# A change to a kernel

A Trainium2 kernel in raw Bass. Each change is traced through the code before it is run; then its result is given, and at the end why.

## The inputs

From the reference program:

~~~python
D_MODEL = 1024
BATCH = 1
SEQ = 512
DEPTH = 2
N_MEM = 256
NORM_EPS = 1e-6
ROPE_THETA = 500000.0
HEAD_DIM = 64
ROT_DIM = HEAD_DIM // 4
BLOCK = 128
LRU_WIDTH = D_MODEL
LRU_HEADS = 4
LRU_HEAD_DIM = LRU_WIDTH // LRU_HEADS
CONV_WIDTH = 4
LRU_C = 8.0
B_HEADS = 8
B_WIDTH = B_HEADS * HEAD_DIM
DILATED_PATTERN = ((128, 1), (512, 4), (2048, 16))
C_HEADS = 16
C_KV_HEADS = 2
C_WINDOW = 128
C_Q_WIDTH = C_HEADS * HEAD_DIM
C_KV_WIDTH = C_KV_HEADS * HEAD_DIM
C_QKV = C_Q_WIDTH + 2 * C_KV_WIDTH
XA_HEADS = 4
XA_HEAD_DIM = 128
XA_WIDTH = XA_HEADS * XA_HEAD_DIM
D_FF = -(-8 * D_MODEL // (3 * 256)) * 256
AB_IN = 2 * LRU_WIDTH + 3 * B_WIDTH
AB_SPLITS = (LRU_WIDTH, 2 * LRU_WIDTH, 2 * LRU_WIDTH + B_WIDTH, 2 * LRU_WIDTH + 2 * B_WIDTH)
AB_OUT = LRU_WIDTH + B_WIDTH
N_EVEN = (DEPTH + 1) // 2
N_ODD = DEPTH // 2
NEG = -1e30
kernel_name = "hybrid_rglru_dilated_swa_sink_block"
~~~

The reference program's inputs, by name, type and shape:

~~~text
x: float32 [1, 512, 1024]
mem: float32 [1, 256, 1024]
mix_norm: float32 [2, 1024]
ab_w_in: float32 [1, 1024, 3584]
lru_conv_w: float32 [1, 4, 1024]
lru_conv_b: float32 [1, 1024]
lru_wa: float32 [1, 4, 256, 256]
lru_ba: float32 [1, 4, 256]
lru_wx: float32 [1, 4, 256, 256]
lru_bx: float32 [1, 4, 256]
lru_lambda: float32 [1, 1024]
ab_w_out: float32 [1, 1536, 1024]
c_w_qkv: float32 [1, 1024, 1280]
c_b_qkv: float32 [1, 1280]
c_sinks: float32 [1, 16]
c_w_out: float32 [1, 1024, 1024]
c_b_out: float32 [1, 1024]
xa_norm: float32 [2, 1024]
xa_mem_norm: float32 [2, 1024]
xa_wq: float32 [2, 1024, 512]
xa_wkv: float32 [2, 1024, 1024]
xa_wo: float32 [2, 512, 1024]
ffn_norm: float32 [2, 1024]
ffn_w_gate_up: float32 [2, 1024, 5632]
ffn_w_down: float32 [2, 2816, 1024]
final_norm: float32 [1024]
~~~

## The kernel

This version passes the check below. Parts that the changes do not touch are left out, as marked.

~~~python
import concourse.bass as bass
from concourse import mybir
from contextlib import ExitStack
F32 = mybir.dt.float32
F32R = mybir.dt.float32r
ALU = mybir.AluOpType
ACT = mybir.ActivationFunctionType
AX = mybir.AxisListType
P = 128
T = 512
D = 1024
DB = D // P
TB = T // P
M = 256
MB = M // P
LRU_HEADS = 4
B_HEADS = 8
C_HEADS = 16
HD = 64
XH = 4
D_FF = 2816
# ... lines 22 to 25 left out
BANK = 512
SLOTS = 4
CHUNK = (12, 10)
# ... lines 29 to 69 left out
def xattn_plan():
    return dict(scores=[(i, 0, M, M * i) for i in range(TB)], reduces=[(0, TB, M)], probs=[(M * i, M) for i in range(TB)],
                turns=[(M * i + P * j, BANK * j + P * i) for j in range(MB) for i in range(TB)],
                t_width=MB * BANK, values=[(j, BANK * j, 0, T, j == 0) for j in range(MB)], width=TB * M)
# ... lines 74 to 87 left out
def trunk(nc, x, mem, w_in, w_gates, w_out0, w_qkv, w_out1, xa_wq, xa_wkv, xa_wo, w_gate_up, w_down,
          vectors, gains, mask0, mask1, rope_cos, rope_sin, identity, out):
    ctx = ExitStack()
    with ctx:
        base = 16512
        top = [base]
        def at(name, shape, dt, offset):
            return nc.alloc_sbuf_tensor_at(name, shape, dt, offset=offset)
# ... lines 96 to 100 left out
        z_raw, z_wh = zone(SLOTS * 4096), zone(SLOTS * 4096)
        z_fh, z_fl = zone(4 * CHUNK[0] * T), zone(4 * CHUNK[0] * T)
        z_x, z_y = zone(4 * DB * T), zone(4 * DB * T)
        z_q, z_k, z_v = zone(8192), zone(8192), zone(8192)
        z_mk, z_mv = zone(4096), zone(4096)
# ... lines 106 to 116 left out
        mem_hi = [at("mem_hi0", [P, DB, M], F32R, z_y), f_hi[:, 8:12, :].rearrange("p a (b n) -> p (a b) n", n=M)]
        mem_lo = [at("mem_lo0", [P, DB, M], F32R, z_y + 8192), f_lo[:, 8:12, :].rearrange("p a (b n) -> p (a b) n", n=M)]
        xc = at("xc", [P, DB, T], F32, z_x)
        q1 = at("q1", [P, DB, T], F32, z_x)
# ... lines 121 to 123 left out
        rope1 = [at(f"rope1_{i}", [P, T], F32, z_y + 4096 + 2048 * i) for i in range(2)]
        mem_x1 = at("mem_x1", [P, DB, M], F32, z_y + 8192)
        mem_x0 = at("mem_x0", [P, DB, M], F32, z_v)
# ... lines 127 to 132 stand in the diff
        m1 = at("m1", [P, 2 * TB * P], F32, z_k + 4096)
        rope0 = [at(f"rope0_{i}", [P, T], F32, z_fh + 2048 * (8 + i)) for i in range(2)]
        pack0 = [at(f"pack0_{i}", [P, T], F32, o) for i, o in enumerate((z_fh + 2048 * 11, z_fl + 2048 * 8))]
        m0 = at("m0", [P, TB * P], F32, z_fl + 2048 * 11)
        v0 = at("v0", [P, TB, 512], F32, z_v)
        k1_in = at("k1_in", [P, T], F32, z_v)
        v1_t = at("v1_t", [P, T], F32, z_v + 2048)
        v1 = at("v1", [P, TB, P], F32, z_v + 4096)
        mk = at("mk", [P, XH, M], F32, z_mk)
        mv = at("mv", [P, MB, 512], F32, z_mv)
        gate_i = at("gate_i", [P, 2, T], F32, z_mk)
        lru_d = at("lru_d", [P, 4, T], F32, z_mk)
        y_in = at("y_in", [P, 2, T], F32, z_mv)
        gain = at("gain", [P, D], F32, z_x)
        row_sq = at("row_sq", [P, 2 * TB, BANK], F32, z_zh)
        y_out = at("y_out", [P, TB, D], F32, z_zl)
        sq = at("sq", [P, 2, T], F32, z_const)
        acc = at("acc", [P, T], F32, z_const + 4096)
        rstd = at("rstd", [P, T], F32, z_const + 6144)
        ident = at("ident", [P, P], F32, z_const + 8192)
# ... lines 153 to 155 left out
        small = at("small", [P, 8 * 8], F32, z_small)
# ... lines 157 to 165 left out
        ps = ctx.enter_context(nc.psum_tensor("ps", [P, 8, BANK], F32))
        flat = ps[:, :, :].rearrange("p b n -> p (b n)")
        def bank(group, m):
            return (group % 2) * 4 + m
        def sem(name):
            return ctx.enter_context(nc.semaphore(name))
        def v(name, m=0, n=1):
            return vec[:, COL[name] + m:COL[name] + m + n]
        s_ident, s_vec, s_rope, s_mask = [sem(n) for n in ("s_ident", "s_vec", "s_rope", "s_mask")]
# ... lines 175 to 207 left out
        s_qkv1, s_qkv1b, s_q1_done = sem("s_qkv1"), sem("s_qkv1_biased"), sem("s_q1_done")
        s_pack, s_spread = [sem(f"s_pack{i}") for i in range(3)], [sem(f"s_spread{i}") for i in range(3)]
        s_rot = sem("s_packs_rotated")
# ... lines 211 to 217 stand in the diff
        ATTN = {}
        for name in ("xattn0", "xattn1"):
            a = dict(name=name, heads=XH, **xattn_plan())
            a["bank"] = lambda i, g=GROUP0[name]: (i + 4 * (g % 2)) % 8
# ... lines 222 to 229 stand in the diff
            ATTN[name] = a
        mx = dict(name="mixer", **mixer_plan())
        mx_bank = lambda i, g=GROUP0["mixer"]: (i + 4 * (g % 2)) % 8
        mx["s_banks"], mx["k_banks"] = [mx_bank(0), mx_bank(1)], [mx_bank(2), mx_bank(3)]
        mx["t_banks"], mx["o_banks"] = [mx_bank(4), mx_bank(5)], [mx_bank(6), mx_bank(7)]
        wide = 4 * mx["width"]
        early = [z_fh, z_fh + wide, z_fh + 2 * wide, z_fl]
        mx["prob"] = [at(f"prob_mixer{n}", [P, mx["width"]], F32, o)
                      for n, o in enumerate(early + early[:2] + [z_zh + 4 * wide, z_zh + 5 * wide])]
        early = [z_fl + wide, z_fl + 2 * wide]
        mx["prob_t"] = [at(f"prob_t_mixer{n}", [P, mx["width"]], F32, o)
                        for n, o in enumerate(early + early + [z_zh + wide * i for i in range(4)])]
        assert 3 * wide <= 4 * DB * T and z_zh + 6 * wide <= z_raw
# ... lines 243 to 256 left out
        wn = dict(name="window", **window_plan())
# ... lines 258 to 262 left out
        homes = early + [z_zh + wide * (n % 6) for n in range(C_HEADS - 6)]
        wn["prob"] = [at(f"prob_window{n}", [P, wn["width"]], F32, o) for n, o in enumerate(homes)]
        homes = [z_q, z_q + wide, z_mv]
# ... lines 266 to 287 left out
        def _(sp):
            def load_x(i):
                src = x[2 * P * i:2 * P * (i + 1), :].rearrange("(a p) n -> p a n", p=P)
                sp.dma_start(h[:, 2 * i:2 * i + 2, :], src).then_inc(s_x[i], 16)
            seen = [0]
            def unit(u, parts):
# ... lines 294 to 297 left out
                for lo, hi, src in parts:
                    sp.dma_start(raw[:, u_static % SLOTS, :, lo:hi], src).then_inc(s_raw[u_static % SLOTS], 32 // len(parts))
# ... lines 300 to 351 left out
            for i in range(Y_UNITS):
                src = w_in[4 * P * (i % 2):4 * P * (i % 2 + 1), D + 256 * (i // 2):D + 256 * (i // 2) + 256]
                src = src.rearrange("(a p) n -> p a n", p=P)
# ... lines 355 to 357 left out
            for l in (0, 1):
                if l:
# ... lines 360 to 362 left out
                    for j in range(2):
                        src = w_qkv[4 * P * j:4 * P * (j + 1), D:D + 256].rearrange("(a p) n -> p a n", p=P)
                        unit(UNIT0["qkv_kv"] + j, [(0, 256, src[:, 0:2, :]), (256, 512, src[:, 2:4, :])])
                    for i in range(Q_UNITS):
                        src = w_qkv[4 * P * (i % 2):4 * P * (i % 2 + 1), 512 + 256 * (i // 2):512 + 256 * (i // 2) + 256]
                        src = src.rearrange("(a p) n -> p a n", p=P)
# ... lines 369 to 378 left out
                if l == 0:
                    sp.wait_ge(ATTN["xattn0"]["s_filler"], MB)
                    sp.dma_start(mem_x1[:], mem.rearrange("(a p) n -> p a n", p=P)).then_inc(s_mem, 16)
                else:
                    sp.wait_ge(ATTN["xattn1"]["s_filler"], MB)
                    sp.dma_start(gain[:], gains).then_inc(s_vec, 16)
# ... lines 385 to 387 left out
            for t in range(TB):
                for half in range(2):
                    c = slice(half * BANK, (half + 1) * BANK)
                    sp.wait_ge(s_fin_o[half], t + 1)
# ... lines 392 to 394 left out
        def _(pool):
# ... lines 396 to 420 left out
            def high_part(u, slot):
                pool.wait_ge(s_raw[slot], (u - slot + SLOTS) * (32 // SLOTS))
                pool.sem_inc(s_begun, 1)
                pool.tensor_scalar(w_hi[:, slot], raw[:, slot], 1.0, 1.0, ALU.mult, ALU.mult).then_inc(s_hi, 1)
# ... lines 425 to 479 left out
        def _(pe):
# ... lines 481 to 487 left out
            def group(g_static, g, u0_static, u0, units, rhs, done, n=T, before=None, hook=None, first=0, last=None,
                      attention_told=False, only=False, hook_at=None):
                for j in range(first, units if last is None else last):
# ... lines 491 to 497 left out
                    half = (u0_static + j) % SLOTS
# ... lines 499 to 534 left out
            def ahead(name, units, rhs, done, ready, told=True):
                g0, u0 = GROUP0[name], UNIT0[name]
                return lambda j: group(g0, g0, u0, u0, units, rhs, done, before=ready, first=j, last=j + 1,
                                       attention_told=told)
            def norm_sum(norm, g):
# ... lines 540 to 547 left out
                pe.matmul(ps[:, bank(g, 3), :], ones[:], acc[:], start=True, stop=True).then_inc(s_sum, 1)
            def memory_sum(norm, g):
                pe.wait_ge(s_ms, 5)
                pe.wait_ge(s_free[g % 2], free_needed(g))
                pe.matmul(ps[:, bank(g, 2), 0:M], ones[:], mem_rstd[:], start=True, stop=True)
                for t in range(MB):
                    ins = pe.matmul(ps[:, bank(g, 3), t:t + 1], mem_rstd[:, t * P:(t + 1) * P], ones[:, 0:1],
                                    start=True, stop=True)
                ins.then_inc(s_mem_sum, 1)
            def z(k):
                return z_hi[:, k, :], z_lo[:, k, :]
            def f(k):
# ... lines 560 to 578 stand in the diff
                    if n >= 1:
                        pe.wait_ge(a["s_pt"], 2 * n)
                    t0 = a["bank"](4) * BANK
                    for src, dst in a["turns"]:
                        ins = pe.transpose(flat[:, t0 + dst:t0 + dst + P], a["prob"][n % 3][:, src:src + P], ident[:])
                        if n == 2 and (src, dst) == a["turns"][0]:
                            ins.then_inc(s_used, 1)
# ... lines 586 to 599 stand in the diff
                pe.wait_ge(s_free[(g + 1) % 2], free_needed(g + 1))
                fill(0)
                scores(2)
                fill(1)
# ... lines 604 to 615 stand in the diff
            def memory_keys(l, units, halves=(0, 1)):
                a, u0 = (mx, UNIT0["mixer"] + Y_UNITS) if l == 0 else (wn, UNIT0["window"] + Q_UNITS)
                for j in units:
                    pe.wait_ge(s_ml, DB * l + 2 * j + 2)
                    pe.wait_ge(s_lo, u0 + j + 1)
                    half = (u0 + j) % SLOTS
                    for m in [2 * e + i for e in halves for i in range(2)]:
                        o = ps[:, a["k_banks"][m // 2], (m % 2) * M:(m % 2 + 1) * M]
                        for kk in range(2):
                            k = 2 * j + kk
                            mh, ml = mem_hi[l][:, k, :], mem_lo[l][:, k, :]
                            whi, wlo = w_hi[:, half, kk, P * m:P * (m + 1)], w_lo[:, half, kk, P * m:P * (m + 1)]
                            ins = pe.matmul(o, whi, mh, start=k == 0 and m % 2 == 0, stop=False, skip_group_check=True)
                            if m == 0 and kk == 0:
                                ins.then_inc(s_used, 1)
                            pe.matmul(o, whi, ml, start=False, stop=False, skip_group_check=True)
# ... lines 632 to 643 stand in the diff
                        mh, ml = mem_h[:, k, t * P:(t + 1) * P], mem_l[:, k, t * P:(t + 1) * P]
                        ins = pe.matmul(o, mh, w_hi[:, half, kk, :], start=k == 0, stop=False)
                        if j and t == 0 and kk == 0:
                            ins.then_inc(s_used, 1)
                        pe.matmul(o, mh, w_lo[:, half, kk, :], start=False, stop=False)
                        ins = pe.matmul(o, ml, w_hi[:, half, kk, :], start=False, stop=k == DB - 1)
                    if j == 3:
                        ins.then_inc(a["s_filler"], 1)
# ... lines 652 to 698 left out
            def mixer_turns(p, e, c):
# ... lines 700 to 711 left out
                ins.then_inc(mx["s_turned"], 1)
# ... lines 713 to 764 left out
            for l in (0, 1):
                if l:
# ... lines 767 to 770 left out
                    for j in range(2):
                        pe.wait_ge(s_lo, u0 + j + 1)
                        half = (u0 + j) % SLOTS
# ... lines 774 to 781 left out
                    def window_scores(p, c):
# ... lines 783 to 785 left out
                        x_ = 2 * p + c
                        if x_:
                            pe.wait_ge(wn["s_max"], 2 * x_)
# ... lines 789 to 797 left out
                    def window_turns(p, e, c):
# ... lines 799 to 809 left out
                        ins.then_inc(wn["s_turned"], 1)
# ... lines 811 to 912 left out
                    out1_unit(3)
                    stage("out1", 4, f, s_done["out1"], out1[4], first=4)
# ... lines 915 to 923 stand in the diff
                          norm=f"ffn{l}" if c == 0 else None)
                    tiles = D_FF // P * l + sum(CHUNK[:c])
                    if (l, c) != (1, 1):
                        stage(f"down{l}{c}", CHUNK[c] // 2, f, s_done[f"down{l}{c}"],
                              ready=lambda k: pe.wait_ge(s_ff_lo, tiles + k + 1))
            last_g, last_u, last_units = GROUP0["down11"], UNIT0["down11"], CHUNK[1] // 2
            def turn_residual(half):
                pe.wait_ge(s_free[(last_g + half) % 2], free_needed(last_g + half))
                for t in range(TB):
                    for m in range(4):
                        pe.matmul(ps[:, bank(last_g + half, t), P * m:P * (m + 1)], h[:, 4 * half + m, P * t:P * (t + 1)],
                                  ident[:], start=m == 0, stop=False, is_transpose=True, skip_group_check=True)
            def rows_of_unit(half, j, t):
# ... lines 937 to 950 left out
                if j == last_units - 1:
                    ins.then_inc(s_rows[half], 1)
# ... lines 953 to 964 left out
        def _(dve):
# ... lines 966 to 968 left out
            def low_part(u, u_static):
                slot = u_static % SLOTS
                dve.wait_ge(s_hi, u + 1)
                dve.tensor_tensor(w_lo[:, slot], raw[:, slot], w_hi[:, slot].bitcast(F32), ALU.subtract).then_inc(s_lo, 1)
# ... lines 973 to 976 left out
            def residual(norm, done, bias=None, group0=0, norm_next=True, units=()):
                turn = split_turns(*units) if done else {}
                def low(m):
                    dve.wait_ge(s_zh, NORM[norm] * DB + m + 1)
                    dve.scalar_tensor_tensor(z_lo[:, m, :], h[:, m, :], v(f"g_{norm}", m), z_hi[:, m, :].bitcast(F32),
                                             ALU.mult, ALU.subtract).then_inc(s_zl, 1)
# ... lines 983 to 1035 left out
            def memory_one_over_rms():
                dve.wait_ge(s_ms, 7)
                link(dve.reciprocal(mem_rstd[:], mem_rstd[:]))
                link(dve.reciprocal(small[:, 0:2], small[:, 2:4]))
            def memory_low(l, tiles=range(DB)):
                for m in tiles:
                    dve.wait_ge(s_mh, DB * l + m + 1)
                    dve.scalar_tensor_tensor(mem_lo[l][:, m, :], (mem_x0, mem_x1)[l][:, m, :], v(f"g_mem{l}", m),
                                             mem_hi[l][:, m, :].bitcast(F32), ALU.mult, ALU.subtract).then_inc(s_ml, 1)
            def keys_scaled(a):
                for n in range(XH):
# ... lines 1047 to 1062 stand in the diff
                    dve.wait_ge(a["s_scores"], n + 1)
                    s0 = BANK * (a["bank"](0) + 2 * (n % 2))
                    (c, k, w), = a["reduces"]
                    link(dve.tensor_reduce(st[:, 0, 0:TB], flat[:, s0 + c:s0 + c + k * w].rearrange("p (k w) -> p k w", w=w),
                                           AX.X, ALU.max, negate=True))
                    dve.tensor_scalar(st[:, 1, 0:TB], st[:, 0, 0:TB], a["scale"], None, ALU.mult).then_inc(a["s_max"], 1)
                def denominator(n):
                    st = stat[:, n % 3]
# ... lines 1071 to 1082 stand in the diff
                denominator(1)
                maxima(2)
                low_to(u0 + 4)
                turned(0)
# ... lines 1087 to 1100 stand in the diff
                output(a, 3, 3)
                dve.wait_ge(a["s_o_lo"], XH)
                dve.nop().then_inc(s_free[(GROUP0[a["name"]] + 1) % 2], 4)
# ... lines 1104 to 1107 left out
            lam, S = v("lam", 0, DB), [small[:, 8 * i:8 * i + 8] for i in range(8)]
            link(dve.scalar_tensor_tensor(S[1], lam, -1.0, lam, ALU.mult, ALU.max))
            link(dve.tensor_scalar(S[1], S[1], -1.0, None, ALU.mult))
# ... lines 1111 to 1125 left out
            def conv_low(m):
                dve.wait_ge(s_xch, m + 1)
                dve.tensor_tensor(f_lo[:, m, :], xc[:, m, :], f_hi[:, m, :].bitcast(F32), ALU.subtract).then_inc(s_xcl, 1)
# ... lines 1129 to 1148 left out
            def gated(m):
                dve.wait_ge(s_gate, m + 1)
                dve.tensor_tensor(xc[:, m, :], gate_i[:, m % 2, :], xc[:, m, :], ALU.mult).then_inc(s_gx, 1)
            def softplus():
# ... lines 1153 to 1165 left out
                dve.tensor_scalar(S[6], S[6], -LRU_C, None, ALU.mult).then_inc(s_sp, 1)
# ... lines 1167 to 1176 left out
            def decay(m):
                dve.wait_ge(s_at, m + 1)
                dve.scalar_tensor_tensor(lru_r[:, m, :], lru_d[:, m % 4, :], 1.0, lru_r[:, m, :], ALU.add,
                                         ALU.mult).then_inc(s_lq, 1)
# ... lines 1181 to 1184 left out
            def y_tile(m):
# ... lines 1186 to 1188 left out
                dve.tensor_tensor(y_in[:, m % 2, :], ps[:, mx["k_banks"][m % 2], :], rstd[:], ALU.mult).then_inc(s_y, 1)
            def rec(m):
                dve.wait_ge(s_yg, m + 1)
                dve.tensor_tensor(xc[:, m, :], xc[:, m, :], y_in[:, m % 2, :], ALU.mult).then_inc(s_rec, 1)
            def rec_low(m):
                dve.wait_ge(s_rech, m + 1)
                dve.tensor_tensor(f_lo[:, m, :], xc[:, m, :], f_hi[:, m, :].bitcast(F32), ALU.subtract).then_inc(s_recl, 1)
# ... lines 1196 to 1213 left out
            def mixer_maxima(s):
                p, c = divmod(s, 3)
                if p == 2 and c == 0:
                    dve.wait_ge(mx["s_turned"], 6)
# ... lines 1218 to 1229 left out
            def mixer_copied(p, e, c):
                n = 2 * p + e
                dve.wait_ge(mx["s_turned"], 3 * n + c + 1)
# ... lines 1233 to 1235 left out
                dve.tensor_copy(mx["prob_t"][n][:, c0:c0 + w],
                                ps[:, mx["t_banks"][(3 * n + c) % 2], 0:w]).then_inc(mx["s_pt_dve"], 1)
            for s in range(STEPS + 6):
# ... lines 1239 to 1249 left out
                if s == STEPS:
                    keys_scaled(mx)
                    dve.wait_ge(mx["s_filled"], XH)
# ... lines 1253 to 1269 left out
            for l in (0, 1):
                if l:
# ... lines 1272 to 1283 left out
                    def window_maxima(p, c):
                        st = stat0[:, p % 3]
                        if c == 0 and p >= 6:
                            dve.wait_ge(wn["s_turned"], 4 * (p - 2))
# ... lines 1288 to 1302 left out
                    def window_copied(p, e):
                        n = 2 * p + e
                        dve.wait_ge(wn["s_turned"], 2 * n + 1)
# ... lines 1306 to 1308 left out
                        dve.tensor_copy(wn["prob_t"][n][:, 0:w], ps[:, wn["t_banks"][0], 0:w]).then_inc(wn["s_pt_dve"], 1)
# ... lines 1310 to 1375 left out
                    dve.wait_ge(wn["s_filled"], XH)
# ... lines 1377 to 1385 left out
                    output(wn, 5, 5)
                    output(wn, 6, 6)
# ... lines 1388 to 1390 left out
                    output(wn, 7, 7)
                    low_to(wn_unit + 13)
                    low_to(wn_unit + 14)
                    dve.wait_ge(wn["s_o_lo"], PAIRS)
                    dve.nop().then_inc(s_free[(GROUP0["window"] + 1) % 2], 4)
# ... lines 1396 to 1405 stand in the diff
                for c in range(2):
                    g0 = GROUP0[f"up{l}{c}"]
# ... lines 1408 to 1410 left out
                    def ff_group(i, s, g_static):
                        n = n0 + 2 * i + s
                        b0 = (g_static % 2) * 4
                        def low_next(r):
                            low_part(up0 + 6 + r + 4 * s + 8 * i, up0 + 6 + r + 4 * s)
                        for p in range(2):
                            dve.wait_ge(s_ff, 4 * n + p + 1)
                            dve.tensor_tensor(ff_g[:, p, :], ps[:, b0 + p, :], rstd[:], ALU.mult).then_inc(s_ff_gate, 1)
                        low_next(0)
                        for p in range(2):
                            dve.wait_ge(s_ff, 4 * n + p + 3)
                            dve.tensor_tensor(ff_u[:, p, :], ps[:, b0 + 2 + p, :], rstd[:], ALU.mult).then_inc(s_ff_up, 1)
# ... lines 1423 to 1426 left out
                        for p in range(2):
                            dve.wait_ge(s_ff_silu, 2 * n + p + 1)
                            dve.tensor_tensor(ff_u[:, p, :], ff_g[:, p, :], ff_u[:, p, :], ALU.mult).then_inc(s_ff_prod, 1)
                        for p in range(2):
                            tile = bass.ds(4 * i + (2 * s + p), 1)
                            dve.wait_ge(s_ff_hi, 2 * n + p + 1)
                            dve.tensor_tensor(f_lo[:, tile, :], ff_u[:, p:p + 1, :], f_hi[:, tile, :].bitcast(F32),
                                              ALU.subtract).then_inc(s_ff_lo, 1)
# ... lines 1435 to 1452 left out
            for t in range(TB):
                dve.wait_ge(s_sq, len(NORMS) * DB + t + 1)
                dve.tensor_tensor(y_out[:, t, 0:BANK], ps[:, bank(last_g, t), :], gain[:, 0:BANK], ALU.mult).then_inc(s_gained, 1)
            low_to(last_u + 8)
            dve.tensor_scalar(small[:, 8:12], small[:, 0:4], 1.0 / D, EPS, ALU.mult, ALU.add).then_inc(s_mean, 1)
            low_to(last_u + 10)
            for t in range(TB):
                dve.wait_ge(s_rms, len(NORMS) + t + 1)
                dve.reciprocal(small[:, 16 + t:17 + t], small[:, 12 + t:13 + t]).then_inc(s_rstd, 1)
                dve.wait_ge(s_rstd, len(NORMS) + t + 1)
                dve.scalar_tensor_tensor(y_out[:, t, BANK:], ps[:, bank(last_g + 1, t), :], small[:, 16 + t:17 + t],
                                         gain[:, BANK:], ALU.mult, ALU.mult).then_inc(s_fin_o[1], 1)
        @block.scalar
        def _(act):
            def residual(norm):
# ... lines 1468 to 1483 left out
                if norm == "mix0":
                    act.wait_ge(s_tok_sum, 1)
                    act.activation(rms_tok[:, 0:TB], ps[:, bank(GROUP0["in_x"] + 1, 2), 0:TB], ACT.Sqrt, bias=v("eps"),
                                   scale=1.0 / D).then_inc(s_tok_rms, 1)
                act.activation(sq[:, 0, :], ps[:, rms_bank[norm], :], ACT.Sqrt, bias=v("eps"),
                               scale=1.0 / D).then_inc(s_rms, 1)
# ... lines 1490 to 1498 left out
            def memory_root():
                act.wait_ge(s_mem_sum, 1)
                b = bank(GROUP0["gates"], 2)
                act.activation(mem_rstd[:], ps[:, b, 0:M], ACT.Sqrt, bias=v("eps"), scale=1.0 / D).then_inc(s_ms, 1)
                act.activation(small[:, 2:4], ps[:, b + 1, 0:MB], ACT.Sqrt, bias=v("eps"), scale=1.0 / D).then_inc(s_ms, 1)
# ... lines 1504 to 1506 left out
                    act.activation(mem_hi[l][:, m, :], (mem_x0, mem_x1)[l][:, m, :], ACT.Identity,
                                   scale=v(f"g_mem{l}", m)).then_inc(s_mh, 1)
# ... lines 1509 to 1515 stand in the diff
                    if n >= 3:
                        act.wait_ge(a["s_turned"], n - 2)
                    s0 = BANK * (a["bank"](0) + 2 * (n % 2))
                    for i, (c, w) in enumerate(a["probs"]):
                        ins = act.activation(a["prob"][n % 3][:, c:c + w], flat[:, s0 + c:s0 + c + w], ACT.Exp,
                                             bias=st[:, 1, i:i + 1], scale=a["scale"], accum_out=st[:, 2, i:i + 1])
                    ins.then_inc(a["s_exp"], 1)
                    act.wait_ge(a["s_exp"], n + 1)
                    act.nop().then_inc(a["s_read"], 1)
                def turned(n):
# ... lines 1526 to 1544 stand in the diff
            act.dma_start(ident[:], identity).then_inc(s_ident, 16)
            act.wait_ge(s_const, 1)
            act.activation(root[:], ones[:, 0:1], ACT.Sqrt)
# ... lines 1548 to 1550 left out
            for m0_ in (0, 4):
                for i in range(5):
# ... lines 1553 to 1557 left out
                    if i >= 1:
                        act.wait_ge(s_xc, m)
                        act.activation(f_hi[:, m - 1, :], xc[:, m - 1, :], ACT.Copy).then_inc(s_xch, 1)
            memory_root()
            act.wait_ge(s_sp_e, 1)
            act.activation(small[:, 16:24], small[:, 8:16], ACT.Exp).then_inc(s_sp_e, 1)
            def qk_gathered(i, x_):
                for t in range(4):
                    act.wait_ge(s_qk, 4 * i + t + 1)
                    act.dma_start(pack0[i][32 * t:32 * t + 32, :], x_[HD - ROT:HD + ROT, t, :]).then_inc(s_pack[i], 16)
            def qk_spread(i, x_):
                act.wait_ge(s_rot, i + 1)
                for t in range(4):
                    act.dma_start(x_[HD - ROT:HD + ROT, t, :], pack0[i][32 * t:32 * t + 32, :]).then_inc(s_spread[i], 16)
            qk_gathered(0, q0)
            for hd in range(LRU_HEADS):
                g = GROUP0["gates"] + hd
                act.wait_ge(s_done["gates"], 4 * (hd + 1))
                for p in range(2):
                    m = 2 * hd + p
                    act.activation(lru_r[:, m, :], ps[:, bank(g, p), :], ACT.Sigmoid, bias=v("ba", m)).then_inc(s_act, 1)
                    if m >= 2:
                        act.wait_ge(s_gx, m - 1)
                    act.activation(gate_i[:, p, :], ps[:, bank(g, 2 + p), :], ACT.Sigmoid, bias=v("bx", m)).then_inc(s_gate, 1)
# ... lines 1582 to 1587 left out
            for m in range(DB):
# ... lines 1589 to 1592 left out
                act.activation(lru_r[:, m, :], lru_r[:, m, :], ACT.Tanh, scale=small[:, 56:64][:, m:m + 1]).then_inc(s_at, 1)
# ... lines 1594 to 1609 left out
            def rec_high(m):
                act.wait_ge(s_rec, m + 1)
                act.activation(f_hi[:, m, :], xc[:, m, :], ACT.Copy).then_inc(s_rech, 1)
# ... lines 1613 to 1621 left out
            def mixer_copied(p, e, c):
                n = 2 * p + e
                act.wait_ge(mx["s_turned"], 3 * n + c + 1)
# ... lines 1625 to 1629 left out
                act.activation(mx["prob_t"][n][:, c0:c0 + w], ps[:, mx["t_banks"][(3 * n + c) % 2], 0:w],
                               ACT.Copy).then_inc(mx["s_pt_act"], 1)
            for s in range(STEPS + 5):
# ... lines 1633 to 1642 left out
                if s == STEPS:
                    act.wait_ge(mx["s_turned"], 18)
# ... lines 1645 to 1647 left out
            for l in (0, 1):
                if l:
                    def bias(t, n, x_):
                        act.wait_ge(s_qkv1, n)
                        act.activation(x_, x_, ACT.Identity, bias=v("b_qkv", t)).then_inc(s_qkv1b, 1)
# ... lines 1653 to 1679 left out
                    def window_copied(p, e):
                        n = 2 * p + e
                        act.wait_ge(wn["s_turned"], 2 * n + 2)
# ... lines 1683 to 1685 left out
                        act.activation(wn["prob_t"][n][:, c0:c0 + w], ps[:, wn["t_banks"][1], 0:w],
                                       ACT.Copy).then_inc(wn["s_pt_act"], 1)
# ... lines 1688 to 1703 left out
                    act.activation(v1[:, :, :].rearrange("p a n -> p (a n)"), ps[:, wn["t_banks"][0], :],
                                   ACT.Copy).then_inc(s_v1, 1)
# ... lines 1706 to 1739 left out
                    output(wn, 4, 4)
# ... lines 1741 to 1744 left out
                    output(wn, 5, 5)
                    window_exps(7, 1)
                    window_copied(6, 1)
                    window_copied(7, 0)
                    output(wn, 6, 6)
# ... lines 1750 to 1756 stand in the diff
                    def ff_group(i, s):
                        n = n0 + 2 * i + s
# ... lines 1759 to 1761 left out
                        for p in range(2):
                            act.wait_ge(s_ff_prod, 2 * n + p + 1)
                            act.activation(f_hi[:, bass.ds(4 * i + (2 * s + p), 1), :], ff_u[:, p:p + 1, :],
                                           ACT.Copy).then_inc(s_ff_hi, 1)
# ... lines 1766 to 1775 left out
            def row_squares(half, t):
                act.wait_ge(s_rows[half], t + 1)
                n = TB * half + t
                act.activation(row_sq[:, n, :], ps[:, bank(last_g + half, t), :], ACT.Square,
                               accum_out=small[:, n:n + 1]).then_inc(s_sq, 1)
# ... lines 1781 to 1784 left out
            for t in range(TB):
                row_squares(1, t)
                act.wait_ge(s_sq, len(NORMS) * DB + TB + t + 1)
                act.activation(small[:, 12 + t:13 + t], small[:, TB + t:TB + t + 1], ACT.Sqrt, bias=small[:, 8 + t:9 + t],
                               scale=1.0 / D).then_inc(s_rms, 1)
                act.wait_ge(s_gained, t + 1)
                act.wait_ge(s_rstd, len(NORMS) + t + 1)
                act.activation(y_out[:, t, 0:BANK], y_out[:, t, 0:BANK], ACT.Copy,
                               scale=small[:, 16 + t:17 + t]).then_inc(s_fin_o[0], 1)
# ... lines 1794 to 1846 left out
~~~

## The check

Each version is built for the chip and then run in the instruction-level simulator with its race detector on. The run must end, and the outputs must be finite and agree with the reference within bounds. A version can fail by a data race, a semaphore race, a deadlock, NaN or inf, wrong values, a read of memory that it has not written, or a refusal by the build. The simulator fills memory that was never written with NaN and refuses most reads of bytes that still belong to an earlier tile. The race detector takes semaphore waits and drains, with what follows from them, as order. Queue order serves between TensorE's matmuls and transposes, except in the row-tile case below; on another engine it does not order a compute instruction's write after an earlier compute instruction's read, whatever the distance. It also counts as data races, when nothing orders them, two engines on one PSUM bank and 32-partition quadrant, reads included; two matmuls from different row tiles of one tiling mode into one bank and quadrant; and two Pool instructions in which different Q7 cores both read or both write the same 16 partitions, the cores being counted from each operand's start partition. A wait on an engine's compute instruction covers its earlier compute instructions. Most reads of SBUF or PSUM bytes last written under another tensor's name are refused, padding included.

## Change 1, to the kernel above

~~~diff
--- before.py
+++ after.py
@@ -127,6 +127,9 @@
         mem_sq = at("mem_sq", [P, DB, M], F32, z_y + 8192)
         q0 = at("q0", [P, 4, T], F32, z_q)
         qx = at("qx", [P, 4, T], F32, z_q)
+        qx_hi, qx_lo = at("qx_hi", [P, 4, T], F32R, z_v), at("qx_lo", [P, 4, T], F32R, z_q)
+        mk_hi, mk_lo = at("mk_hi", [P, XH, M], F32R, z_k), at("mk_lo", [P, XH, M], F32R, z_mk)
+        mv_hi, mv_lo = at("mv_hi", [P, MB, 512], F32R, z_k + 4096), at("mv_lo", [P, MB, 512], F32R, z_mv)
         xpad = [at(f"xpad{i}", [P, T + CONV], F32, z_k + 2080 * i) for i in range(2)]
         k0 = at("k0", [P, 4, T], F32, z_k)
         k1 = at("k1", [P, 2, T], F32, z_k)
@@ -211,7 +214,8 @@
         s_v1p, s_v1 = sem("s_v1_turned"), sem("s_v1")
         s_ms, s_mem_sum = sem("s_mem_rms"), sem("s_mem_sum")
         s_mh, s_ml = sem("s_mem_hi"), sem("s_mem_lo")
-        s_xq = sem("s_xq")
+        s_xq, s_xh, s_xl = sem("s_xq"), sem("s_cross_hi"), sem("s_cross_lo")
+        s_pth = sem("s_prob_turned_hi")
         s_rows, s_fin_o = [sem("s_rows_left"), sem("s_rows_right")], [sem("s_final_left"), sem("s_final_right")]
         s_gained, s_mean = sem("s_left_gained"), sem("s_left_mean")
         s_out = sem("s_out")
@@ -222,8 +226,10 @@
             a["o_banks"], a["scale"] = [a["bank"](i) for i in (6, 7)], P ** -0.5
             a["prob"] = [at(f"prob_{name}{i}", [P, a["width"]], F32, z_zh + 4 * a["width"] * i) for i in range(3)]
             z_turned = z_zh + 12 * a["width"]
-            a["prob_t"] = [at(f"prob_t_{name}{i}", [P, a["t_width"]], F32, z_turned + 4 * a["t_width"] * i) for i in range(3)]
-            assert z_turned + 12 * a["t_width"] <= z_raw
+            homes = [z_turned, z_turned + 8 * a["t_width"], z_x]
+            a["prob_th"] = [at(f"prob_th_{name}{i}", [P, a["t_width"]], F32R, o) for i, o in enumerate(homes)]
+            a["prob_tl"] = [at(f"prob_tl_{name}{i}", [P, a["t_width"]], F32R, o + 4 * a["t_width"]) for i, o in enumerate(homes)]
+            assert z_turned + 16 * a["t_width"] <= z_raw
             for s in ("scores", "max", "read", "exp", "rden", "prob", "turned", "pt", "head", "o_hi", "o_lo",
                       "filler", "filled"):
                 a["s_" + s] = sem(f"s_{name}_{s}")
@@ -560,19 +566,25 @@
                 return f_hi[:, k, :], f_lo[:, k, :]
             def z_ready(norm):
                 return lambda k: pe.wait_ge(s_zl, NORM[norm] * DB + k + 1)
-            def attention(a, q, key, value, ready, fill, next_unit):
+            def attention(a, l, fill, next_unit):
                 g = GROUP0[a["name"]]
                 pe.wait_ge(s_free[g % 2], free_needed(g))
                 def scores(n):
-                    ready(n)
+                    if n == 0:
+                        pe.wait_ge(s_xl, 8 * l + 2)
+                    pe.wait_ge(s_xl, 8 * l + 2 + n + 1)
                     if n >= 2:
                         pe.wait_ge(a["s_read"], n - 1)
                     b0 = BANK * (a["bank"](0) + 2 * (n % 2))
                     for i, k0_, nk, c in a["scores"]:
-                        ins = pe.matmul(flat[:, b0 + c:b0 + c + nk], q(n)[:, i * P:(i + 1) * P],
-                                        key(n)[:, k0_:k0_ + nk], start=True, stop=True)
+                        o = flat[:, b0 + c:b0 + c + nk]
+                        qh, ql = qx_hi[:, n, i * P:(i + 1) * P], qx_lo[:, n, i * P:(i + 1) * P]
+                        kh, kl = mk_hi[:, n, k0_:k0_ + nk], mk_lo[:, n, k0_:k0_ + nk]
+                        ins = pe.matmul(o, qh, kh, start=True, stop=False)
                         if n == 0 and i == 0:
                             ins.then_inc(s_used, 1)
+                        pe.matmul(o, qh, kl, start=False, stop=False)
+                        ins = pe.matmul(o, ql, kh, start=False, stop=True)
                     ins.then_inc(a["s_scores"], 1)
                 def turns(n):
                     pe.wait_ge(a["s_prob"], n + 1)
@@ -586,14 +598,17 @@
                     ins.then_inc(a["s_turned"], 1)
                 def values(n):
                     pe.wait_ge(a["s_pt"], 2 * (n + 1))
-                    if n == 0:
-                        pe.wait_ge(a["s_filled"], 2)
                     if n >= 2:
                         pe.wait_ge(a["s_o_lo"], n - 1)
                     last = len(a["values"]) - 1
                     for x_, (j, src, q0_, nq, start) in enumerate(a["values"]):
-                        ins = pe.matmul(ps[:, a["o_banks"][n % 2], q0_:q0_ + nq], value(n, j),
-                                        a["prob_t"][n % 3][:, src:src + nq], start=start, stop=x_ == last)
+                        if n == 0:
+                            pe.wait_ge(s_xl, 8 * l + 6 + j + 1)
+                        o, c = ps[:, a["o_banks"][n % 2], q0_:q0_ + nq], slice(P * n, P * (n + 1))
+                        th, tl = a["prob_th"][n % 3][:, src:src + nq], a["prob_tl"][n % 3][:, src:src + nq]
+                        pe.matmul(o, mv_hi[:, j, c], th, start=start, stop=False)
+                        pe.matmul(o, mv_hi[:, j, c], tl, start=False, stop=False)
+                        ins = pe.matmul(o, mv_lo[:, j, c], th, start=False, stop=x_ == last)
                     ins.then_inc(a["s_head"], 1)
                 scores(0)
                 scores(1)
@@ -604,12 +619,13 @@
                 turns(0)
                 scores(3)
                 fill(2)
+                fill(3, (0,))
                 turns(1)
-                fill(3)
+                fill(3, (1,))
                 turns(2)
                 values(0)
+                turns(3)
                 values(1)
-                turns(3)
                 values(2)
                 next_unit(0)
                 values(3)
@@ -632,12 +648,12 @@
                             ins = pe.matmul(o, wlo, mh, start=False, stop=k == DB - 1, skip_group_check=True)
                         if j == 3 and m % 2:
                             ins.then_inc(a["s_filler"], 1)
-            def memory_values(l, j):
+            def memory_values(l, j, tiles=range(MB)):
                 a, u0 = ATTN[f"xattn{l}"], UNIT0[f"xattn{l}"]
                 mem_h, mem_l = mem_hi[l], mem_lo[l]
                 pe.wait_ge(s_lo, u0 + j + 1)
                 half = (u0 + j) % SLOTS
-                for t in range(MB):
+                for t in tiles:
                     o = ps[:, a["o_banks"][t], :]
                     for kk in range(2):
                         k = 2 * j + kk
@@ -915,9 +931,7 @@
                 stage(f"xq{l}", 4, z, s_done[f"xq{l}"], ready=z_ready(f"xa{l}"), norm=f"xa{l}")
                 ax = ATTN[f"xattn{l}"]
                 xo = (f"xo{l}", 2, f, s_done[f"xo{l}"], lambda k: pe.wait_ge(ax["s_o_lo"], k + 1))
-                attention(ax, lambda n: qx[:, n, :], lambda n: mk[:, n, :],
-                          lambda n, j: mv[:, j, P * n:P * (n + 1)], lambda n: pe.wait_ge(s_xq, XH * l + n + 1),
-                          lambda j: memory_values(l, j), ahead(*xo))
+                attention(ax, l, lambda j, tiles=range(MB): memory_values(l, j, tiles), ahead(*xo))
                 stage(*xo, first=1)
                 for c in range(2):
                     stage(f"up{l}{c}", 4, z, s_ff, ready=z_ready(f"ffn{l}") if c == 0 else None,
@@ -1047,16 +1061,26 @@
                     dve.wait_ge(a["s_filler"], n // 2 + 1)
                     dve.tensor_tensor(mk[:, n, :], ps[:, a["k_banks"][n // 2], (n % 2) * M:(n % 2 + 1) * M], mem_rstd[:],
                                       ALU.mult).then_inc(a["s_filled"], 1)
-            def values_scaled(a):
-                for t in range(MB):
-                    dve.wait_ge(a["s_filler"], t + 1)
-                    dve.tensor_scalar(mv[:, t, :], ps[:, a["o_banks"][t], :], small[:, t:t + 1], None,
-                                      ALU.mult).then_inc(a["s_filled"], 1)
+            def keys_low(l):
+                for b in range(2):
+                    dve.wait_ge(s_xh, 8 * l + b + 1)
+                    dve.tensor_tensor(mk_lo[:, 2 * b:2 * b + 2, :], mk[:, 2 * b:2 * b + 2, :],
+                                      mk_hi[:, 2 * b:2 * b + 2, :].bitcast(F32), ALU.subtract).then_inc(s_xl, 1)
+            def values_scaled(a, t):
+                dve.wait_ge(a["s_filler"], t + 1)
+                dve.tensor_scalar(mv[:, t, :], ps[:, a["o_banks"][t], :], small[:, t:t + 1], None,
+                                  ALU.mult).then_inc(a["s_filled"], 1)
+            def values_low(l, t):
+                dve.wait_ge(s_xh, 8 * l + 6 + t + 1)
+                dve.tensor_tensor(mv_lo[:, t, :], mv[:, t, :], mv_hi[:, t, :].bitcast(F32), ALU.subtract).then_inc(s_xl, 1)
+            def query_low(l, t):
+                dve.wait_ge(s_xh, 8 * l + 2 + t + 1)
+                dve.tensor_tensor(qx_lo[:, t, :], qx[:, t, :], qx_hi[:, t, :].bitcast(F32), ALU.subtract).then_inc(s_xl, 1)
             def output(a, tile, k):
                 dve.wait_ge(a["s_o_hi"], tile + 1)
                 dve.tensor_tensor(f_lo[:, k, :], ps[:, a["o_banks"][tile % 2], :], f_hi[:, k, :].bitcast(F32),
                                   ALU.subtract).then_inc(a["s_o_lo"], 1)
-            def attention(a):
+            def attention(a, l):
                 u0 = UNIT0[a["name"]]
                 def maxima(n):
                     st = stat[:, n % 3]
@@ -1071,12 +1095,15 @@
                     dve.wait_ge(a["s_exp"], n + 1)
                     dve.reciprocal(st[:, 4, 0:TB], st[:, 2, 0:TB]).then_inc(a["s_rden"], 1)
                 def turned(n):
-                    dve.wait_ge(a["s_turned"], n + 1)
                     if n >= 3:
                         dve.wait_ge(a["s_head"], n - 2)
-                    t0 = a["bank"](4) * BANK
-                    dve.tensor_copy(a["prob_t"][n % 3][:, BANK:], flat[:, t0 + BANK:t0 + 2 * BANK]).then_inc(a["s_pt"], 1)
+                    for half in range(2):
+                        dve.wait_ge(s_pth, 2 * XH * l + 2 * n + half + 1)
+                        c, t0 = slice(BANK * half, BANK * (half + 1)), (a["bank"](4) + half) * BANK
+                        dve.tensor_tensor(a["prob_tl"][n % 3][:, c], flat[:, t0:t0 + BANK],
+                                          a["prob_th"][n % 3][:, c].bitcast(F32), ALU.subtract).then_inc(a["s_pt"], 1)
                 maxima(0)
+                query_low(l, 3)
                 maxima(1)
                 low_to(u0 + 3)
                 denominator(0)
@@ -1087,14 +1114,17 @@
                 denominator(2)
                 maxima(3)
                 low_to(u0 + 5)
+                values_scaled(a, 0)
                 turned(1)
+                values_low(l, 0)
                 denominator(3)
-                values_scaled(a)
+                values_scaled(a, 1)
+                values_low(l, 1)
                 turned(2)
+                output(a, 0, 0)
                 low_to(u0 + 6)
-                output(a, 0, 0)
+                turned(3)
                 output(a, 1, 1)
-                turned(3)
                 low_to(u0 + 7)
                 output(a, 2, 2)
                 low_to(u0 + 8)
@@ -1396,10 +1426,13 @@
                     residual("xa1", s_done["out1"], bias="b_out", group0=GROUP0["out1"],
                              units=(UNIT0["out1"] + 4, UNIT0["xq1"]))
                 one_over_rms(f"xa{l}")
+                keys_low(l)
                 for t in range(4):
                     scaled(qx[:, t, :], GROUP0[f"xq{l}"], t, s_done[f"xq{l}"], t + 1)
                     dve.nop().then_inc(s_xq, 1)
-                attention(ATTN[f"xattn{l}"])
+                    if t:
+                        query_low(l, t - 1)
+                attention(ATTN[f"xattn{l}"], l)
                 residual(f"ffn{l}", s_done[f"xo{l}"], group0=GROUP0[f"xo{l}"],
                          units=(UNIT0[f"xo{l}"] + 2, UNIT0[f"up{l}0"]))
                 one_over_rms(f"ffn{l}")
@@ -1509,7 +1542,7 @@
             def output(a, tile, k):
                 act.wait_ge(a["s_head"], tile + 1)
                 act.activation(f_hi[:, k, :], ps[:, a["o_banks"][tile % 2], :], ACT.Copy).then_inc(a["s_o_hi"], 1)
-            def attention(a):
+            def attention(a, l):
                 def exps(n):
                     st = stat[:, n % 3]
                     act.wait_ge(a["s_max"], n + 1)
@@ -1526,19 +1559,33 @@
                     act.wait_ge(a["s_turned"], n + 1)
                     if n >= 3:
                         act.wait_ge(a["s_head"], n - 2)
-                    t0 = a["bank"](4) * BANK
-                    act.activation(a["prob_t"][n % 3][:, 0:BANK], flat[:, t0:t0 + BANK], ACT.Copy).then_inc(a["s_pt"], 1)
+                    for half in range(2):
+                        t0 = (a["bank"](4) + half) * BANK
+                        act.activation(a["prob_th"][n % 3][:, BANK * half:BANK * (half + 1)], flat[:, t0:t0 + BANK],
+                                       ACT.Copy).then_inc(s_pth, 1)
+                def values_high(t):
+                    act.wait_ge(a["s_filled"], t + 1)
+                    act.activation(mv_hi[:, t, :], mv[:, t, :], ACT.Copy).then_inc(s_xh, 1)
+                act.wait_ge((mx, wn)[l]["s_filled"], XH)
+                for b in range(2):
+                    act.activation(mk_hi[:, 2 * b:2 * b + 2, :].rearrange("p a n -> p (a n)"),
+                                   mk[:, 2 * b:2 * b + 2, :].rearrange("p a n -> p (a n)"), ACT.Copy).then_inc(s_xh, 1)
+                for t in range(4):
+                    act.wait_ge(s_xq, XH * l + t + 1)
+                    act.activation(qx_hi[:, t, :], qx[:, t, :], ACT.Copy).then_inc(s_xh, 1)
                 exps(0)
                 exps(1)
                 exps(2)
                 turned(0)
                 exps(3)
                 act.nop().then_inc(s_free[GROUP0[a["name"]] % 2], 4)
+                values_high(0)
                 turned(1)
+                values_high(1)
                 turned(2)
                 output(a, 0, 0)
+                turned(3)
                 output(a, 1, 1)
-                turned(3)
                 output(a, 2, 2)
                 output(a, 3, 3)
             act.dma_start(vec[:], vectors).then_inc(s_vec, 16)
@@ -1750,7 +1797,7 @@
                     window_copied(7, 1)
                     output(wn, 7, 7)
                     residual("xa1")
-                attention(ATTN[f"xattn{l}"])
+                attention(ATTN[f"xattn{l}"], l)
                 residual(f"ffn{l}")
                 for c in range(2):
                     n0 = (D_FF // P * l + sum(CHUNK[:c])) // 2
~~~

### Trace

1. The diff, hunk by hunk:
 - Allocations: `qx_hi` at z_v (8192 B), `qx_lo` over `qx` at z_q, `mk_hi` at z_k (4096 B), `mk_lo` over `mk`, `mv_hi` at z_k+4096 (4096 B), `mv_lo` over `mv`.
 - Semaphores: `s_xh`, `s_xl`, `s_pth` are new.
 - ATTN: `prob_t` becomes `prob_th`/`prob_tl`; three homes: z_turned, z_turned+8192, z_x.
 - PE `attention`: scores and values become three F32R matmuls each; the wait on `s_filled` goes; waits on `s_xl` come; `turns(3)` moves before `values(1)`; `fill(3)` is split by tile.
 - PE `memory_values`: takes `tiles`. Call site: arguments change.
 - DVE: `keys_low`, `values_low`, `query_low` are new; `values_scaled` is per tile; `turned` makes two low halves; the order of the sequence changes. Its caller interleaves `query_low`.
 - ACT: highs of keys, queries and values; `turned` makes two high halves; order changes. Its call site passes `l`.

2. Does the low part in place spoil its own source? `query_low` writes `qx_lo[:, t]` from `qx[:, t]`, same addresses, element for element, after `dve.wait_ge(s_xh, 8 * l + 2 + t + 1)`. ACT is the only other reader of `qx[t]`, and its activation raises that count. fp32 `tensor_tensor` runs at 1x on the VectorE, so no port runs ahead to a second half. The same holds for `mk` and `mv`. Closed.

3. Counts of `s_xh` and `s_xl` for l=0. ACT: 2 keys, 4 queries, 2 values = 8. DVE: 2, 4, 2 = 8, in the same order (`keys_low`, queries 0..2 in the caller, query 3 after `maxima(0)`, values 0 and 1). `scores(n)` waits for 2+n+1: 3, 4, 5, 6. `values(0)` waits for 7, then 8. For l=1 all are offset by 8. Each count has one incrementing engine, in queue order, and every increment is on an instruction that follows a wait. The counts match.

4. Does the removed `s_filled` wait leave the o-banks open? Memory values land in `o_banks[t]`; `values_scaled(a, t)` reads them. `values(0)` writes bank 0 after s_xl=7, raised by `values_low(l, 0)`, which follows `s_xh` 7, raised after ACT's `s_filled` wait. Bank 1 is first overwritten by `values(1)`, after s_xl=8. The old order is carried by the new chain.

5. PSUM in `turned`. ACT copies half 0 (bank 4 of the group), raises `s_pth` to 2*4*l+2n+1, then half 1. DVE waits per half, so DVE reads bank 4 while ACT reads the next bank. `turns(n)` waits for `s_pt >= 2n`; both increments per head now come from DVE, each behind ACT's read. No two engines share a bank.

6. Accumulation. In `scores`, each query tile's three matmuls start with `start=True` and finish before the next tile; the next `start=True` in the same bank clears bits only, and the finished columns keep their data. `values` keeps one start per head: j=0 has `start`, and later matmuls accumulate. F32R with F32R is the pairing already used with `w_hi` and `mem_hi`.

7. Deadlock? PE: scores(3), fill(2), fill(3,(0,)), turns(1), fill(3,(1,)), turns(2), values(0), turns(3). `turns(1)` wants s_pt=2, DVE's `turned(0)`, behind ACT's `turned(0)`, which wants s_turned=1. `turns(2)` wants s_pt=4: DVE `turned(1)`, after `values_scaled(a, 0)`, which wants s_filler=1 from fill(3,(0,)), earlier on PE. ACT `turned(1)` is behind `values_high(0)`, which wants s_filled=1. `values(0)` wants `values_low(l, 1)`, which needs s_filler=2 from fill(3,(1,)), already issued, and ACT `values_high(1)`, after `turned(1)`. `turned(3)` wants s_head=1 from `values(0)`. No cycle. The s_used mark in `memory_values` fires only for t==0, so it fires once per unit.

8. Space of `prob_th`/`prob_tl`. width = 1024, t_width = 1024. z_turned = z_zh+12288; two homes of 8192 end at z_zh+28672. The assertion states `z_turned + 16 * a["t_width"] <= z_raw`; the z_hi and z_lo pair of 16384 each puts this at 28672 against 32768, if the zones lie directly before z_raw (those lines are left out). Readers of z in the xq stage finish before any score, so before any exp.

9. z_k and z_v. `m1` lives at z_k+4096, under `mv_hi`. For l=1 the window is over by then. For l=0 the question is when SP loads `m1`; those lines are left out, so nothing is settled. `v0`, `mem_x0` and `v1` at z_v belong to phases before the cross attention.

10. The third home: z_x. `prob_th_{name}2` covers z_x..z_x+4095, `prob_tl_{name}2` z_x+4096..z_x+8191. Who else uses z_x during a cross attention? `xc` and `q1` belong to the mixer and the window. But `gain = at("gain", [P, D], F32, z_x)` is 1024*4 = 4096 B, exactly `prob_th_xattn1_2`. Its load is printed and not in the diff:
 `sp.wait_ge(ATTN["xattn1"]["s_filler"], MB)`
 `sp.dma_start(gain[:], gains).then_inc(s_vec, 16)`.
 MB = 2. In l=1, s_filler gets 1 from fill(3,(0,)) and 2 from fill(3,(1,)). On PE, turns(2), values(0), turns(3), values(1) and values(2) all follow that second increment.

11. Is anything closing it? n=2 uses slot 2%3=2. ACT `turned(2)` writes `prob_th[2]` after s_turned=3, i.e. after turns(2), which is issued after fill(3,(1,)). `values(2)` reads it later still. The wait directly before the DMA is s_filler=2 alone. SP waits for neither `s_head` nor `s_pt`; ACT, DVE and PE have no wait on the gain load's `s_vec` in these printed attention lines. An unseen SP wait just ahead would have to name an event after `values(2)`, yet the printed wait for the earlier s_filler stands directly before the load. So the DMA's write and ACT's write of the same 4096 bytes are unordered, as are the write and the reads by DVE and PE.

12. In the old version, prob_t slots lay all in the z area, and at xattn1 z_x held only dead `q1`, so the load was safe. For xattn0 the l==0 branch loads `mem_x1` at z_y+8192, apart from z_x; the race is thus in the second layer only.

13. Weighing. The collision of `gain` with `prob_th_xattn1_2` holds on every schedule as an unordered pair: a DMA write against ACT's write and PE's reads. Depending on timing it could instead surface as a read of bytes written under another name, or as a spoilt final gain, but the race detector should report the unordered accesses first. The `m1` question remains open and would be of the same kind. The forecast is a data race.

Verdict before the run: it fails with a data race (chance of passing: 5 in 100).

### Result

The version failed with a data race.

~~~text
RaceCondition: Single-core race (core 0)
WRITE(prob_th_xattn12_131) without proper synchronization with prior op WRITE(gain_99) that updates s_vec to 32, but this WRITE only waited on s_vec >= 16. The prior op is SDMA packets on HWDGE queue of SP (qSPDynamicHW) engines 0,1,2,3,4,5,6,7,8,9,10,11,12,13,14,15 (#240 on engine 0).
Prior Instruction I-604 :  SP DMACopy wait:S[s_xattn1_filler]>=2 out=[dt.float32@gain_99_set:[[1024, 128], [1, 1024]]] in=[dt.float32@in_gains_set:[[1024, 128], [1, 1024]]] queue=qSPDynamicHW mode=Copy oob_is_err=True cce_op=AluOpType.bypass single_packet=False ant_dge_precooked=True  update:S[s_vec]+=16
Current Instruction I-10707 : ACT Activation wait:S[s_xattn1_turned]>=3 out=[dt.float32r@prob_th_xattn12_131_set:[[1024, 128], [1, 512]]] in=[dt.float32@ps_set+2048:[[4096, 128], [1, 512]], 0, 1, 0] func=ActivationFunctionType.Copy  update:S[s_prob_turned_hi]++1
~~~

## Trying a fix

Steps 10 and 11 found this: `gain_99`, I-604, released by `s_xattn1_filler` >= 2, meets ACT's I-10707 write of `prob_th_xattn12_131`, which follows `s_xattn1_turned` >= 3. ACT has only `s_vec` >= 16. The load must follow `values(2)`, hence `s_head` >= 3.

~~~diff
--- before.py
+++ after.py
@@ -386,10 +386,9 @@
                     sp.wait_ge(ATTN["xattn0"]["s_filler"], MB)
                     sp.dma_start(mem_x1[:], mem.rearrange("(a p) n -> p a n", p=P)).then_inc(s_mem, 16)
-                else:
-                    sp.wait_ge(ATTN["xattn1"]["s_filler"], MB)
-                    sp.dma_start(gain[:], gains).then_inc(s_vec, 16)
                 ff(l, 0)
                 ff(l, 1)
             assert seen[0] == UNITS
+            sp.wait_ge(ATTN["xattn1"]["s_head"], 3)
+            sp.dma_start(gain[:], gains).then_inc(s_vec, 16)
             for t in range(TB):
                 for half in range(2):
~~~

`s_head` >= 3 covers PE's reads of slot 2 and, through `s_pt` >= 6, the ACT and DVE accesses; head 3 uses slot 0. Placed before the output stores, the wait cannot hold up weight loads that `values(2)` may need. The `s_vec` total stays 32. The risks are a left-out `s_vec` wait that comes before the last weight units can load, and a later fault that the race hid. Passing is likely. Chance of passing: 82 in 100.

The patched version passed the check.

The pass confirms that the load is now ordered behind slot 2's last use; the patched version was not run on a chip. The patch cures the fault and gives up the early load of `gain`, beside layer 1's remaining work. That no needed weight load waits behind it was argued partly from left-out lines. Waiting for `s_head` at the old place was open too, but not tried.

## Why change 1 failed

The deciding rule, implied by the message: a compute instruction's write needs a wait that covers the completion of an earlier DMA of SP's HWDGE queue on the same bytes, or the DMA must be released after the last use. Here only the second serves, since a write that waited for the load would still overwrite the gains before the final output reads them. The Trainium skill's DMA page agrees that only the full increment shows that the data has landed. Before the change the `prob_t` slots lay outside z_x.

By the code a chip could be harmed too (not run): if the load lands first, `turned(2)` overwrites the gains that the final output multiplies by; if it lands after that write but before the last read, it overwrites probabilities before or while they are read.

The trace in hindsight. The forecast was right, and steps 10 and 11 decided it.

One detail of step 7 is false on recount: the mark in `memory_values` does not fire once per unit, since its guard `if j and t == 0 and kk == 0` skips unit 0. The change leaves that guard alone, so nothing in the verdict rests on it.

Step 8 rested on left-out lines for the placing of the zones; its 28672 against 32768 recounts correctly. Step 9 left `m1` at z_k+4096 open, because its load is not printed. The patched version keeps that layout of `mv_hi`, so the check found no fault there. Step 11's doubt about an unseen SP wait is settled by the detector, which found no order between the load and ACT's write.

To carry over. When scratch gains a new home in a zone, list every other tensor at that offset, including late constants that a DMA prefetches. Check that the prefetch's wait covers the last use of the scratch, that the scratch is first written only after the constant has landed and been read for the last time, or that the byte ranges are disjoint.
